# A change to a kernel

A Trainium2 kernel in raw Bass. Each change is traced through the code before it is run; then its result is given, and at the end why.

## The inputs

From the reference program:

~~~python
D_MODEL = 1024
BATCH = 1
SEQ = 512
DEPTH = 1
ATT_PATTERNS = ((128, 1), (512, 4), (2048, 16))
ATT_GROUPS = len(ATT_PATTERNS)
ATT_HEADS = 8
ATT_HEAD_DIM = 64
ATT_WIDTH = ATT_HEADS * ATT_HEAD_DIM
ATT_BLOCK = 128
RWKV_WIDTH = D_MODEL
RWKV_HEAD_DIM = 64
RWKV_HEADS = RWKV_WIDTH // RWKV_HEAD_DIM
DECAY_LORA = 64
AAA_LORA = 64
GATE_LORA = 160
D_FF = 2816
CONV_WIDTH = 3
N_BRANCHES = 2
ATT_IN = ATT_GROUPS * 3 * ATT_WIDTH
RWKV_IN = 3 * RWKV_WIDTH + DECAY_LORA + AAA_LORA + GATE_LORA
GATE_IN = N_BRANCHES * D_MODEL
N_IN = ATT_IN + RWKV_IN + GATE_IN
RMS_EPS = 1e-6
GN_EPS = 64e-5
CHUNK = 64
Q_BLOCK = 128
MLA_HEADS = 8
MLA_NOPE = 64
MLA_ROPE = 32
MLA_QK = MLA_NOPE + MLA_ROPE
MLA_V = 64
Q_LORA = 256
KV_LORA = 128
ROPE_BASE = 10000.0
CA_HEADS = 8
CA_HEAD_DIM = 64
LEFT_CHUNKS = 8
BAND = (LEFT_CHUNKS + 1) * CHUNK
MAX_REL = 256
MLA_WIDTH = MLA_HEADS * MLA_V
CA_WIDTH = CA_HEADS * CA_HEAD_DIM
N_GROUPS = 4
EXPERTS_PER_GROUP = 8
TOP_K = 2
EXPERT_FF = 256
def setup_inputs(seed=0):
    out = dict(first_inputs(seed))
    for name, value in second_inputs(seed + 1).items():
        if name != "x":
            out[name + "_2"] = value
    return out
def setup_inputs(seed=0):
    import zlib
    import numpy as np
    out = dict(_drawn_inputs(seed))
    spreads = {}
    factors = {'norm1_w': 2.967,
     'b_gate': 4.536,
     'w2': 7.34,
     'a0': 4.233,
     'k_k': 4.53,
     'k_a': 3.9,
     'lnx_w': 4.505,
     'lnx_b': 7.19,
     'conv_b': 3.769,
     'g_mix_2': 4.79,
     'g_q_2': 8.0,
     'g_kv_2': 8.0,
     'b_rg_2': 18.691,
     'b_re_2': 17.972,
     'g_final_2': 7.793,
     'g_ffn_2': 5.404}
    for name, (base, spread) in spreads.items():
        noise = np.random.default_rng([zlib.crc32(name.encode()), seed]).standard_normal(out[name].shape)
        drawn = base * np.exp(spread * noise) if base else spread * noise
        out[name] = __import__('jax').numpy.asarray(drawn.astype(out[name].dtype))
    for name, factor in factors.items():
        out[name] = (out[name] * factor).astype(out[name].dtype)
    return out
~~~

## The kernel

This version passes the check below. Parts that the changes do not touch are left out, as marked.

~~~python
from contextlib import ExitStack
import numpy as np
import concourse.bass as bass
from concourse import mybir
F32 = mybir.dt.float32
F32R = mybir.dt.float32r
I32 = mybir.dt.int32
ACT = mybir.ActivationFunctionType
ALU = mybir.AluOpType
AX = mybir.AxisListType
P = 128
T = 512
# ... lines 13 to 15 left out
SLOT = 2048
# ... lines 17 to 103 left out
        self.eng, self.sem, self.n, self.off = eng, sem, 0, 0
# ... lines 105 to 108 left out
    def done(self, ins):
        self.eng.wait_ge(self.sem, self(ins))
def build(nc, a, stop=99):
    with ExitStack() as ctx:
# ... lines 113 to 116 left out
        def sem(name):
            return ctx.enter_context(nc.semaphore(name))
        ring = sb("ring", [P, R, SLOT])
# ... lines 120 to 126 left out
        def area(at, *dims):
            n = int(np.prod(dims))
            v = arena[:, at:at + n]
            if len(dims) == 1:
                return v
            if len(dims) == 2:
                return v.rearrange("p (a b) -> p a b", b=dims[1])
            return v.rearrange("p (a b c) -> p a b c", b=dims[1], c=dims[2])
# ... lines 135 to 144 left out
        FIRST_W = [area(i * SLOT, KT, 256) for i in range(8 - FIRST_ON_PE)]
# ... lines 146 to 172 left out
        W1_HIGH = rounded("w1_high", offset_of["arena"] + 20224 * 4, 2, SLOT)
        H_LOW = rounded("h_low", offset_of["hT"], KT, T)
        W_HIGH = rounded("w_high", offset_of["arena"] + 23552 * 4, 2, SLOT)
        WO_HIGH = rounded("w_o_high", offset_of["arena"] + 4096 * 4, 2, SLOT)
# ... lines 177 to 181 left out
        W_LOW = rounded("w_low", offset_of["ring"], R, SLOT)
# ... lines 183 to 200 left out
        OUT_W_HIGH = ([rounded(f"w_small_{i}", offset_of["arena"] + (13824 + i * 1024) * 4, SLOT // 2)[:, :] for i in range(2)]
                      + [rounded(f"w_large_{i}", offset_of["arena"] + (16896 + i * SLOT) * 4, SLOT)[:, :] for i in range(2)])
# ... lines 203 to 212 left out
        def out_weight(i):
            m = FIRST["mla_out"] + 4 + i
            size = SLOT // 2 if i < 4 or (i < 12 and i % 2 == 1) else SLOT
# ... lines 216 to 218 left out
        IN2_W_HIGH = [rounded(f"in2_w_high_{i}", offset_of["arena"] + at * 4, SLOT)[:, :] for i, at in enumerate((18944, 20992, 14848, 28672))]
        def in2_weight(i):
            m = FIRST["in2"] + i
            size = SLOT // 2 if i == 2 else SLOT
            return m, IN2_W_HIGH[i if i < 2 else 2 + i % 2][:, 0:size], ring[:, m % R, 0:size], W_LOW[:, m % R, 0:size]
        H2T = area(4096, 4, D)
        H2_HIGH = rounded("h2_high", offset_of["hT"], 4, D)
        H2_LOW = rounded("h2_low", offset_of["arena"] + 4096 * 4, 4, D)
        PICKS = rounded("picks", offset_of["arena"] + 10240 * 4, 4, 4 * SLOTS)
        XE = [[area(at, 2, 4 * SLOTS) for at in (8192, 8704, 9216, 9728)], [area(at, 2, 4 * SLOTS) for at in (36864, 37376, 15872, 32768)]]
        SG, MH, MHT = area(11264, 256), area(11520, 256), area(11776, 2, 2 * SLOTS)
        YO = area(12288, 2, D)
        WR, BRT = area(12288, KT, 36), area(12576, 36)
        RL, LOGITS = area(12672, 4, 36), area(8192, T)
        rt_ = [area(12832 + 160 * i, 160) for i in range(12)]
        C2S = small[:, 88:96]
        mod2 = small[:, 96:144]
        rt_e = area(14880, 20)
        MCON = area(14912, 224)
        BEF, SLOT_NO, ROWS = MCON[:, 0:128], MCON[:, 128:192], MCON[:, 192:224]
        SEL, F1, F2 = [area(15136 + 128 * i_, 4, 32) for i_ in range(3)]
        RK, RM = area(15520, 4, 32), area(15648, 4, 36)
        NRD, SINK = area(15844, 4), area(15848, 12)
        IDX = area(15796, 8).bitcast(mybir.dt.uint32)
        WGT, ROW0, RANK2, RANK_IN, WGT_IN = [area(15804 + 8 * i_, 8) for i_ in range(5)]
# ... lines 244 to 249 stand in the diff
        SQUARES = area(16896, 4, T)
        RSTD_F = area(34304, T)
        NM, DEN = [small[:, at:at + 4].rearrange("p (a b) -> p a b", b=2) for at in (6, 10)]
        RD = small[:, 14:16]
        PK = small[:, 144:160].rearrange("p (a b c) -> p a b c", b=2, c=4)
        OMU, OKA, GAIN = small[:, 20:47], small[:, 48:56], small[:, 56:64]
        PLS = [small[:, 64:72], small[:, 72:80]]
        RSTD = sb("rstd", [P, T])[:, :]
        full = [sem(f"full{i}") for i in range(R)]
        half_done = sem("half_done")
        freed = {"A": sem("freed_by_act"), "D": sem("freed_by_dve")}
        act_link, dve_link, pool_link = sem("act_link"), sem("dve_link"), sem("pool_link")
        got_const, got_x, got_lora, got_g2, got_masks, got_x1 = [sem(n) for n in (
            "got_const", "got_x", "got_lora", "got_g2", "got_masks", "got_x1")]
        squared, summed, rooted, normed = sem("squared"), sem("summed"), sem("rooted"), sem("normed")
        first_full = [sem(f"first_block_loaded_{i}") for i in range(8 - FIRST_ON_PE)]
        first_summed, first_columned, first_scaled = sem("first_summed"), sem("first_columns_made"), sem("first_scaled")
        consts_made, columned = sem("consts_made"), sem("columns_made")
        ada_full, ada_used = [sem("ada_even_loaded"), sem("ada_odd_loaded")], sem("ada_used")
        scaled = sem("scaled")
        logged = sem("logarithm_made")
# ... lines 271 to 285 left out
            "scored", "masked", "peaked", "probbed", "turned", "turned_copied", "weighed", "outed", "diagonal_made")]
        squares_added = sem("squares_added")
        ADDED_AT = {1: 0, 2: KT - 1, 4: 3 * (KT - 1)}
        SQUARED_AT = {0: 0, 1: KT, 2: 2 * KT, 4: 4 * KT, 5: 5 * KT}
        norm_scaled, norm_applied = sem("norm_scaled"), sem("norm_applied")
        SCALED_AT, APPLIED_AT = {1: 0, 3: 8, 4: 16}, {1: 0, 3: 8, 2: 16, 4: 24}
        h_high, w_high, w_low = [sem(n) for n in ("h_high_made", "weights_high_made", "weights_low_made")]
        h1_high, h1_low, w_split, w1_high = [sem(n) for n in ("h1_high_made", "h1_low_made", "weights_split", "weights_cast")]
        convd, silud, hidd = sem("conv_scaled"), sem("silu_ready"), sem("hidden_ready")
        silu_c, got_bias, got_pos, got_router = sem("silu_c"), sem("got_bias"), sem("got_positions"), sem("got_router")
        bias_row, bias_out = sem("bias_row"), sem("bias_out")
        lat_sq, lat_sum, lat_root, lat_ready = [sem("latent_" + n) for n in ("squared", "summed", "rooted", "ready")]
        angled, rotated, band_ready = sem("angled"), sem("sines"), sem("band_ready")
        h2_high, h2_low = sem("h2_high_made"), sem("h2_low_made")
        logits_copied, logits_turned = sem("logits_copied"), sem("logits_turned")
        routed, route_exp, h2_made, h2_ready, selected, ranked, counted, rounds_ready, indexed = [sem(n) for n in (
            "logits_made", "route_exp", "h2_made", "h2_ready", "selected", "ranked", "counted", "rounds_ready", "indexed")]
        gu_done, down_made, placed, gathered, xe_ready, silu_m, mhid = [sem(n) for n in (
            "gate_up_done", "down_made", "placed", "gathered", "tokens_ready", "moe_silu", "moe_hidden")]
        expert_full = [sem("expert_" + n) for n in ("gate_even", "gate_odd", "up_even", "up_odd", "down_even", "down_odd")]
        second_full = [sem("second_" + n) for n in ("gate_even", "gate_odd", "up_even", "up_odd", "down_even", "down_odd")]
        hid_turned, hid_ready = sem("moe_hidden_turned"), sem("moe_hidden_ready")
# ... lines 308 to 313 stand in the diff
        out_scaled = sem("out_scaled")
        stored = sem("stored")
        HALVES = {"lora": (0, 3), "rkv": (0, 24), "rw_out": (8, 8), "qk": (12, 12), "v": (6, 6),
                  "at_gate": (8, 0), "at_out": (0, 8), "w_o": (0, 8), "up": (0, 44), "down": (0, 8),
                  "in2": (9, 8), "lat2": (14, 14), "mla_out": (8, 8), "band_out": (8, 8),
                  "w_out2": (0, 8), "moe": (0, 8)}
        BEFORE, na, nd = {}, 0, 0
        for ph, _k in PHASES:
            BEFORE[ph] = {"A": na, "D": nd}
            x_, y_ = HALVES.get(ph, (0, 0))
            na, nd = na + x_, nd + y_
        def full_value(m):
            up0, up1 = FIRST["up"], FIRST["up"] + 22
            ups = sum(1 for x in range(up0, min(m, up1 - 1) + 1) if x % R == m % R)
            return 16 * (m // R + 1 + ups)
        def drain_psum(pe, phase):
            for e in "AD":
                if BEFORE[phase][e]:
                    pe.wait_ge(freed[e], BEFORE[phase][e])
        def bc(v, n):
            return v.unsqueeze(2).broadcast_to([v.shape[0], v.shape[1], n])
# ... lines 335 to 347 left out
        def parts1(pair, i):
            qt, hp = pair
# ... lines 350 to 365 left out
        def parts_mla(pair, i):
            qt, hp = pair
# ... lines 368 to 372 left out
        def parts_band(pair, i):
            qt, hp = pair
# ... lines 375 to 386 left out
        def _(sp):
            for src, dst in ((a["consts"][:, 0:CONST_AT["near"][0]], const[:]), (a["cols"], cols[:])):
                sp.dma_start(dst, src).then_inc(got_const, 16)
            xv = a["x"].rearrange("(k p) t -> p k t", p=P)
            n = [0]
            def load(src, parts=P):
                m = n[0]
                n[0] += 1
                if m >= R:
                    sp.wait_ge(half_done, 2 * (m - R) + 2)
                size = src.shape[1] * src.shape[2]
                dst = ring[0:parts, m % R, 0:size].rearrange("p (k c) -> p k c", c=src.shape[2])
                sp.dma_start(dst, src).then_inc(full[m % R], 16)
            def wcols(w, c0, nc_=256):
                return w.rearrange("(k p) c -> p k c", p=P)[:, :, c0:c0 + nc_]
            def load_summed(i):
                sp.dma_start(FIRST_W[i], wcols(a["w_ada"], (FIRST_ON_PE + i) * 256)).then_inc(first_full[i], 16)
# ... lines 404 to 406 left out
            sp.dma_start(x_in, xv).then_inc(got_x, 16)
            for i in range(FIRST_ON_PE, len(FIRST_W)):
                load_summed(i)
            sp.dma_start(W2A2[0:64, :], a["w2"]).then_inc(got_lora, 16)
            sp.dma_start(W2A2[64:128, :], a["a2"]).then_inc(got_lora, 16)
            def load_ada(step):
                for i in ADA_STEPS[step]:
                    if i >= 2:
                        sp.wait_ge(ada_used, i - 1)
                    name, j = ("w_ada", 8 + i // 2) if i < 32 else ("w_ada_2", (i - 32) // 2)
                    rows = a[name].rearrange("(k p) c -> p k c", p=P)[:, i % 2 * 4:i % 2 * 4 + 4]
                    sp.dma_start(ADA_TILE[i % 2], rows[:, :, j * 256:j * 256 + 256]).then_inc(ada_full[i % 2], 16)
# ... lines 419 to 430 left out
            sp.wait_ge(made, 4 * NJOBS)
            sp.wait_ge(emptD, 4 * PER_QUAD["D"])
            sp.wait_ge(emptA, 4 * PER_QUAD["A"])
            sp.dma_start(G2[:, 0, :], a["g2"][0:128, :]).then_inc(got_g2, 16)
            sp.dma_start(G2[0:32, 1, :], a["g2"][128:160, :]).then_inc(got_g2, 16)
            for step in range(20):
                if step in (0, 6, 12, 16):
                    load(wcols(a["w_rwkv_out"], (0, 6, 12, 16).index(step) * 256))
                load_ada(step)
# ... lines 440 to 443 left out
            for i, c0 in enumerate(AFTER):
                load_ada(20 + i)
                load(wcols(a["w_in"], c0))
                if i == 3:
                    sp.wait_ge(half_done, 2 * FIRST["qk"])
                    sp.dma_start(masks, a["consts"][:, CONST_AT["near"][0]:CONST_AT["near"][0] + 1792]).then_inc(got_masks, 16)
# ... lines 450 to 453 left out
            for g in range(4):
                load(wcols(a["w_o"], g * 256))
                if g == 0:
                    sp.wait_ge(scored, SCORED[len(pairs)])
                    sp.dma_start(xT, xv).then_inc(got_x1, 16)
            upv = a["w_up"].rearrange("(k p) (g c) -> p g k c", p=P, g=2)
            first = n[0]
            def up_load(m, j):
                for g in range(2):
                    dst = ring[:, m % R, :].rearrange("p (g k c) -> p g k c", g=2, c=P)[:, g]
                    sp.dma_start(dst, upv[:, g, :, j]).then_inc(full[m % R], 8 * 2)
            with sp.Fori(0, 5) as i:
                for j in range(R):
                    m = first + j
                    sp.wait_ge(half_done, i * (2 * R) + (2 * (m - R) + 2))
                    up_load(m, bass.ds(i * (R * P) + j * P, P))
            for j in range(20, 22):
                m = first + j
                sp.wait_ge(half_done, 2 * (m - R) + 2)
                up_load(m, bass.ds(j * P, P))
# ... lines 474 to 491 left out
            for g in range(4):
                load(wcols(a["w_in_2"], 1952 + g * 256))
            for g in range(4):
                load(wcols(a["w_oa_2"], g * 256))
            for g in range(4):
                load(wcols(a["w_in_2"], 1952 + D + g * 256))
                load(wcols(a["w_ob_2"], g * 256))
            for g in range(4):
                load(wcols(a["w_out_2"], g * 256))
            if stop < 6:
                return
            gv = a["w_gate_2"].rearrange("e (p k) f -> p e k f", p=P)
            uv = a["w_up_2"].rearrange("e (p k) f -> p e k f", p=P)
            wd = a["w_down_2"].rearrange("e (k p) d -> p e k d", p=P)
            PARTS = ((0, gv, 256), (1, uv, 256), (2, wd, D))
            def expert_load(dst, w, c_, expert, signal):
                sp.dma_start(dst.rearrange("p (k c) -> p k c", c=c_),
                             w[:, expert].rearrange("p e k c -> p (e k) c")).then_inc(signal, 16)
            for part, w, c_ in PARTS:
                for e in range(2):
                    sp.wait_ge(half_done, 2 * (n[0] - R) + 2 * min(2 * part + e, R - 1) + 2)
                    expert_load(EXPERT_W[2 * part + e], w, c_, bass.ds(e, 1), expert_full[2 * part + e])
# ... lines 514 to 527 stand in the diff
                quad = sp.snap(q % 8, min_val=0, max_val=7)
                for j in range(2):
                    pair = q * 2 + j
                    for part, w, c_ in PARTS:
                        sp.wait_ge(*((gu_done, pair * 2 + 1), (gu_done, pair * 2 + 2), (down_made, pair + 1))[part])
                        for e in range(2):
                            expert_load(EXPERT_W[2 * part + e], w, c_, bass.ds(quad * 4 + (2 * j + e), 1), expert_full[2 * part + e])
            outv = a["out"].rearrange("(k p) t -> p k t", p=P)
            for k in range(0, KT, 2):
                sp.wait_ge(out_scaled, k + 2)
                sp.dma_start(outv[:, k:k + 2], hT[:, k:k + 2]).then_inc(stored, 16)
            sp.wait_ge(stored, 16 * 4)
        @block.tensor
        def _(pe):
            n = [0]
            def slot():
                m = n[0]
                n[0] += 1
                pe.wait_ge(full[m % R], full_value(m))
                return m
            def half(m, hf, bank, rhs, width=P, kts=KT, out=None, start=True, stop=True, inc=1, cols_=256, slot_=None):
                w = ring[:, m % R, 0:kts * cols_].rearrange("p (k c) -> p k c", c=cols_)
# ... lines 550 to 753 left out
            def columns_of(step):
                for i in ADA_STEPS[step] if step >= 0 else ():
# ... lines 756 to 1105 left out
            for tt in range(4):
                for t_ in range(tt + 1):
                    mm = pe.matmul(ps[:, 6, tt * 32:tt * 32 + 32], BEF if t_ == tt else ones, SEL[:, t_, :],
                                   start=(t_ == 0), stop=(t_ == tt))
            mm.then_inc(ranked, 1)
            for t_ in range(4):
                mm = pe.matmul(ps[:, 3, 0:32], ones, SEL[:, t_, :], start=(t_ == 0), stop=(t_ == 3))
            mm.then_inc(counted, 1)
            pe.wait_ge(h2_ready, 8)
            pe.wait_ge(rounds_ready, 1)
            rounds = pe.value_load(NRD[0:1, 0:1].bitcast(I32), min_val=1, max_val=T // SLOTS)
            def gather(k):
                for tt in range(4):
                    for i_, x_ in enumerate((H2_LOW, H2_HIGH)):
                        mm = pe.matmul(ps[:, k // 2 % 2, k % 2 * 256:k % 2 * 256 + 256], x_[:, tt, k * P:k * P + P], PICKS[:, tt, :],
                                       start=(tt == 0 and i_ == 0), stop=(tt == 3 and i_ == 1))
                if k % 2:
                    mm.then_inc(gathered, 1)
            pe.wait_ge(h2_low, 8)
            pe.wait_ge(placed, 4)
            for k in range(KT):
# ... lines 1127 to 1133 stand in the diff
                    for k in range(KT):
                        if j == 0 and part == 0 and k == 6:
# ... lines 1136 to 1142 stand in the diff
                                           start=(k == 0), stop=(k == KT - 1))
                    mm.then_inc(gu_done, 1)
                if j == 0:
                    pe.wait_ge(placed, step * 4 + 8)
                    gather(0)
                    gather(1)
                else:
                    pe.wait_ge(xe_ready, step * 4 + 5)
                    gather(4)
                pe.wait_ge(mhid, pair + 1)
                for f in range(2):
                    mm = pe.transpose(ps[:, 6, f * P:f * P + P], MH[:, f * P:f * P + P], ident)
                mm.then_inc(hid_turned, 1)
                if j == 0:
                    gather(2)
                    gather(3)
                else:
                    gather(5)
                pe.wait_ge(hid_ready, pair + 1)
                pe.wait_ge(copied["A"], pair + 1)
                pe.wait_ge(copied["D"], pair + 1)
                for e in range(2):
                    pe.wait_ge(full_[4 + e], loaded)
                for c in range(2):
                    for f in range(2):
                        for e in range(2):
                            w = weights[4 + e].rearrange("p (k c) -> p k c", c=D)
                            mm = pe.matmul(ps[e * SLOTS:(e + 1) * SLOTS, 4 + c, :], MHT[:, f, e * SLOTS:(e + 1) * SLOTS],
                                           w[:, f, c * 512:c * 512 + 512], start=(f == 0), stop=(f == 1))
                mm.then_inc(down_made, 1)
                if j:
# ... lines 1174 to 1187 stand in the diff
                for k in range(KT):
                    mm = pe.transpose(ps[:, MIX_BANK[k], tt * P:tt * P + P], GX[:, tt, k * P:k * P + P], ident)
                    if tt == 3:
                        mm.then_inc(mix_turned, 1)
            pe.wait_ge(freed["D"], BEFORE["moe"]["D"] + 1)
            norm_sum(5)
        @block.scalar
        def _(act):
            lg = Link(act, logged)
            act.wait_ge(got_const, 32)
            def norm_square(k, ready, value):
                act.wait_ge(ready, value)
                act.activation(hT[:, k, :], xT[:, k, :], ACT.Square).then_inc(squared, 1)
            def norm_apply(k_norm, gains, shifts):
                for k in range(KT):
                    act.wait_ge(norm_scaled, SCALED_AT[k_norm] + k + 1)
                    act.activation(hT[:, k, :], hT[:, k, :], ACT.Identity, scale=gains[:, k:k + 1],
                                   bias=shifts[:, k:k + 1]).then_inc(norm_applied, 1)
            def norm_root(k_norm):
                act.preload_act_table_set("natural_log_exp_and_others")
                act.wait_ge(summed, k_norm + 1)
                lg.done(act.activation(RSTD, ps[:, 6, :], ACT.Ln, scale=1.0 / D, bias=EPSC))
                act.activation(RSTD, RSTD, ACT.Exp, scale=-0.5, bias=ZERO).then_inc(rooted, 1)
# ... lines 1211 to 1242 left out
            for q in range(4):
# ... lines 1244 to 1262 left out
                for s in range(2):
                    act.wait_ge(cum, 2 * q + s + 1)
                    t_ = tmp[s]
                    act.activation(t_[7], t_[5], ACT.Exp, scale=-KAPPA).then_inc(decay, 1)
                    act.activation(t_[8], t_[5], ACT.Exp, scale=KAPPA).then_inc(decay, 1)
                    act.activation(t_[6], t_[6], ACT.Exp, scale=-KAPPA).then_inc(decay, 1)
                scale_own(2)
                for s in range(2):
                    act.wait_ge(emptD, job_emptied(q, JOB_AT["ssq", s])[1])
                    lg.done(act.activation(tmp[s][10], tmp[s][10], ACT.Ln, bias=ZERO))
                    act.activation(tmp[s][10], tmp[s][10], ACT.Exp, scale=-0.5, bias=ZERO).then_inc(decay, 1)
# ... lines 1274 to 1294 left out
            def y_roots(j):
# ... lines 1296 to 1300 left out
                act.activation(rs, rs, ACT.Exp, scale=-0.5, bias=ZERO).then_inc(y_root, 1)
# ... lines 1302 to 1359 left out
            def out_weight_high(i):
                if i >= 16:
                    return
                m, high, full_, _ = out_weight(i)
# ... lines 1364 to 1366 left out
                act.activation(high, full_, ACT.Copy).then_inc(out_w_high, 1)
            def high_piece(piece):
                act.activation(piece[1], piece[0], ACT.Copy).then_inc(piece_high, 1)
            def attend(u0, parts_of, prob, probT, gates_beside=False, split_beside=False):
                def exp(i, e):
# ... lines 1372 to 1375 left out
                    act.activation(p_, p_, ACT.Exp, scale=pt["scale"], bias=NM[:, i % 2, e:e + 1],
# ... lines 1377 to 1460 left out
            def up_col(tap, g, jj, cb):
                base = (COL_AT["conv_w"] + tap * 44 if tap < 3 else COL_AT["conv_b"]) + g * FT
                i = cb(jj)
                return cols[:, base + i:base + i + 1] if isinstance(i, int) else cols[:, bass.ds(i + base, 1)]
# ... lines 1465 to 1486 left out
            def in2_weight_high(i):
                if i >= 9:
                    return
                m, high, full_, _ = in2_weight(i)
# ... lines 1491 to 1493 left out
                act.activation(high, full_, ACT.Copy).then_inc(in2_w_high, 1)
# ... lines 1495 to 1504 left out
            act.activation(RSTD, RSTD, ACT.Exp, scale=-0.5, bias=ZERO).then_inc(rooted, 1)
# ... lines 1506 to 1518 left out
            act.activation(RSTD_F, RSTD_F, ACT.Exp, scale=-0.5, bias=ZERO).then_inc(rooted, 1)
# ... lines 1520 to 1541 left out
            act.activation(LRT, LRT, ACT.Exp, scale=-0.5, bias=ZERO).then_inc(lat_root, 2)
# ... lines 1543 to 1562 left out
            for g in range(4):
                for hf in range(2):
                    i = 2 * g + hf
                    act.wait_ge(half_done, 2 * FIRST["band_out"] + 4 * g + hf + 1)
                    if i >= 2:
                        act.wait_ge(freed["D"], BEFORE["band_out"]["D"] + i - 1)
                    elif i == 0:
                        act.wait_ge(freed["D"], BEFORE["band_out"]["D"])
                    act.activation(gate2[:, i % 2, :], ps[:, i % 2, :], ACT.Sigmoid, bias=ZERO).then_inc(freed["A"], 1)
                out_weight_high(6 + 2 * g)
                for k in range(2 * g - 2, 2 * g) if g else ():
                    high_piece(M2_PIECES[k])
                out_weight_high(7 + 2 * g)
            for k in range(6, 8):
                act.wait_ge(freed["D"], BEFORE["band_out"]["D"] + k + 1)
                high_piece(M2_PIECES[k])
            out_weight_high(14)
            for k in range(KT):
                norm_square(k, freed["D"], BEFORE["w_out2"]["D"] + k + 1)
                if k == 1:
                    out_weight_high(15)
            norm_root(4)
# ... lines 1585 to 1596 stand in the diff
                    act.activation(H2_HIGH[:, tt, hf * 512:hf * 512 + 512], H2T[:, tt, hf * 512:hf * 512 + 512],
                                   ACT.Copy).then_inc(h2_high, 1)
            act.activation(SINK[:, 0:1], ZERO, ACT.Copy).then_inc(copied["A"], 1)
            for b in range(2):
                act.activation(SINK[:, 2 + b:3 + b], ZERO, ACT.Copy).then_inc(y_stored[b], 16)
            act.wait_ge(rounds_ready, 1)
            rounds = act.value_load(NRD[0:1, 0:1].bitcast(I32), min_val=1, max_val=T // SLOTS)
            ybuf = a["y_scratch"].rearrange("(e t) d -> t e d", t=2 * SLOTS)
            def tokens(value, par, quarter):
                act.wait_ge(gathered, value)
                act.activation(XE[par][quarter].rearrange("p k s -> p (k s)"), ps[:, quarter % 2, :], ACT.Copy).then_inc(xe_ready, 1)
            for quarter in range(4):
                tokens(quarter + 1, 0, quarter)
            with act.Fori(0, rounds) as r:
                with act.Fori(0, 4) as i:
                    for par, j in ((0, 0), (0, 1), (1, 0), (1, 1)):
                        pair = r * 16 + i * 4 + (2 * par + j)
                        quarters = r * 32 + i * 8 + (4 * par + 5)
                        act.wait_ge(gu_done, pair * 2 + 3)
                        act.activation(SG, ps[:, 2, 0:256], ACT.Silu).then_inc(silu_m, 1)
                        tokens(quarters + 2 * j, 1 - par, 2 * j)
                        if j == 0:
                            tokens(quarters + 1, 1 - par, 1)
                        act.wait_ge(down_made, pair + 2)
                        act.wait_ge(y_stored[j], r * 128 + i * 32 + (16 * par + 16))
                        act.activation(YO[:, j, 0:512], ps[:, 4, :], ACT.Copy).then_inc(copied["A"], 1)
                        act.wait_ge(copied["A"], pair + 2)
                        act.wait_ge(copied["D"], pair + 2)
                        act.dma_start(ybuf[:, bass.ds(i * 4 + (2 * par + j), 1), :].rearrange("t e d -> t (e d)"),
                                      YO[:, j, :]).then_inc(y_stored[j], 16)
                        if j:
                            tokens(quarters + 3, 1 - par, 3)
# ... lines 1629 to 1634 left out
        def _(pool):
# ... lines 1636 to 1661 left out
                pool.tensor_tensor(W_LOW[:, slot_, 0:size], ring[:, slot_, 0:size], W_HIGH[:, d % 2, 0:size].bitcast(F32),
                                   ALU.subtract).then_inc(w_low, 1)
            if stop < 5:
                return
            pool.wait_ge(half_done, 2 * FIRST["in2"])
            pool.wait_ge(freed["D"], BEFORE["in2"]["D"])
            pool.dma_start(BROW[0:8, 255:640], a["rel_reversed"][:, 0:385]).then_inc(bias_row, 16)
            pool.dma_start(CH, a["consts"][:, CONST_AT["chunked"][0]:CONST_AT["chunked"][0] + T]).then_inc(got_pos, 16)
            pool.dma_start(ANG[:, 3, :].bitcast(I32), a["positions"].partition_broadcast(P)).then_inc(got_pos, 16)
            pool.wait_ge(bias_row, 16)
            pool.tensor_copy(BROW[0:8, 0:255], BROW[0:8, 255:256].broadcast_to([8, 255])).then_inc(pool_link, 1)
            pool.wait_ge(pool_link, 1)
            pool.dma_start(a["bias_scratch"][:, 0:16, :], BROW[0:8, :].unsqueeze(1).broadcast_to([8, 16, 640])).then_inc(bias_out, 16)
            pool.wait_ge(bias_out, 16)
            for i in range(8):
                pool.dma_start(BT[16 * i:16 * i + 16], bass.AP(a["bias_scratch"].tensor, 127 - 16 * i, [[639, 16], [P * 640, 8], [1, T]])).then_inc(got_bias, 16)
            if stop < 6:
                return
            pool.wait_ge(half_done, 2 * FIRST["w_out2"])
            pool.wait_ge(freed["D"], BEFORE["w_out2"]["D"])
            pool.dma_start(WR[:, :, 0:4], a["w_rg_2"].rearrange("(k p) c -> p k c", p=P)).then_inc(got_router, 16)
# ... lines 1683 to 1688 stand in the diff
                pool.wait_ge(indexed, r + 1)
                for b in range(2):
                    pool.wait_ge(y_stored[b], r * 128 + 144)
                pool.tensor_tensor(SINK[:, 10:11], ZERO, ZERO, ALU.add).then_inc(round_held, 1)
                for tt in range(4):
                    for w in range(2):
                        pool.indirect_dma_start(GY[:, 2 * tt + w, :], None, a["y_scratch"],
                                                bass.IndirectOffsetOnAxis(ap=IDX[:, 2 * tt + w:2 * tt + w + 1], axis=0)).then_inc(fetched[tt], 16)
                pool.wait_ge(round_held, r + 1)
        @block.vector
        def _(dve):
            lk = Link(dve, dve_link)
            tt, ts, stt = dve.tensor_tensor, dve.tensor_scalar, dve.scalar_tensor_tensor
            lk(dve.memset(EPSC, EPS))
            lk(dve.memset(GNC, GN_EPS))
            lk(dve.memset(EPS_SQUARED, EPS * EPS))
            dve.memset(ZERO, 0.0).then_inc(dve_link, 1)
            lk.n += 1
            dve.wait_ge(dve_link, lk.n)
            dve.wait_ge(got_const, 32)
            lk.done(tt(WEIGHED, col("norm_f_w", 0, 8), col("norm_f_w", 0, 8), ALU.mult))
            lk.done(ts(OMU, col("mu", 0, 27), -1.0, 1.0, ALU.mult, ALU.add))
# ... lines 1711 to 1721 left out
            def ada_rest(step):
                for i in ADA_STEPS[step]:
# ... lines 1724 to 1913 left out
            def out_weight_low(i):
                if i >= 16:
                    return
                _, high, full_, low = out_weight(i)
                dve.wait_ge(out_w_high, i + 1)
                tt(low, full_, high.bitcast(F32), ALU.subtract).then_inc(out_w_low, 1)
# ... lines 1920 to 1996 left out
            def in2_weight_low(i):
                if i >= 9:
                    return
                _, high, full_, low = in2_weight(i)
                dve.wait_ge(in2_w_high, i + 1)
                tt(low, full_, high.bitcast(F32), ALU.subtract).then_inc(in2_w_low, 1)
# ... lines 2003 to 2031 left out
            def up_slot(jj, cb, lbase):
# ... lines 2033 to 2044 left out
                high, low = ((HID_HIGH[:, i, :], HID_LOW[0][:, i, :]) if isinstance(i, int) else
                             [v.rearrange("p a t -> p (a t)") for v in (HID_HIGH[:, bass.ds(i, 1), :], HID_LOW[1][:, bass.ds(i - 2, 1), :])])
# ... lines 2047 to 2051 left out
            def up_col(tap, g, jj, cb):
                base = COL_AT["conv_w"] + tap * 44 + g * FT
                i = cb(jj)
                return cols[:, base + i:base + i + 1] if isinstance(i, int) else cols[:, bass.ds(i + base, 1)]
# ... lines 2056 to 2204 left out
            first_max(O2, SCR8, E2, M2, 8)
            ex = rt_e.rearrange("p (t k) -> p t k", k=5)
            lk.done(tt(ex[:, :, 0:4], LG, bc(GM, 4), ALU.subtract))
            tt(ex[:, :, 4], M2, M1, ALU.subtract).then_inc(route_exp, 1)
            dve.wait_ge(route_exp, 2)
            red(GS, ex[:, :, 0:4], ALU.add)
            W1, W2 = rt_[9][:, 0:4], rt_[9][:, 4:8]
            lk.done(ts(W1, ex[:, :, 4], 1.0, None, ALU.add))
            lk.done(tt(W1, W1, GS, ALU.mult))
            lk.done(dve.reciprocal(W1, W1))
            lk.done(tt(W2, W1, ex[:, :, 4], ALU.mult))
            for tt_ in range(4):
                lk.done(dve.tensor_copy(WGT[:, 2 * tt_:2 * tt_ + 1], W1[:, tt_:tt_ + 1]))
                lk.done(dve.tensor_copy(WGT[:, 2 * tt_ + 1:2 * tt_ + 2], W2[:, tt_:tt_ + 1]))
            for F_, O_ in ((F1, O1), (F2, O2)):
                for tt_ in range(4):
                    lk.done(tt(F_[:, tt_].rearrange("p (g e) -> p g e", e=8), bc(OG[:, tt_], 8), rep(O_[:, tt_], 4), ALU.mult))
            tt(SEL, F1, F2, ALU.add).then_inc(selected, 1)
            def low_tokens(hf):
                for tt_ in range(4):
                    dve.wait_ge(h2_high, 4 * hf + tt_ + 1)
# ... lines 2226 to 2231 stand in the diff
            lk.done(dve.tensor_reduce(NRD[:, 1:2], ps[:, 3, 0:32], AX.X, ALU.max))
            lk.done(ts(NRD[:, 1:2], NRD[:, 1:2], 1.0 / SLOTS, (SLOTS - 1.0) / SLOTS - 0.5 + 0.5 / SLOTS, ALU.mult, ALU.add))
            lk.done(ts(NRD[:, 1:2], NRD[:, 1:2], ROUND, -ROUND, ALU.add, ALU.add))
            dve.tensor_copy(NRD[:, 0:1].bitcast(I32), NRD[:, 1:2]).then_inc(rounds_ready, 1)
            far = 4096.0
            lk.done(stt(RM[:, :, 0:32], SEL, -far, RK, ALU.mult, ALU.add))
            lk.done(ts(RM[:, :, 0:32], RM[:, :, 0:32], far, None, ALU.add))
            lk.done(ts(RM[:, :, 32:36], RM[:, :, 0:4], -float(SLOTS), None, ALU.add))
            ts(SINK[:, 4:5], ZERO, 1.0, None, ALU.add).then_inc(copied["D"], 1)
            ts(SINK[:, 6:7], ZERO, 1.0, None, ALU.add).then_inc(down_made, 1)
            ts(SINK[:, 8:9], ZERO, 1.0, None, ALU.add).then_inc(gu_done, 2)
            def place(col_, which):
                rank_ = RM[:, :, col_:col_ + 1] if isinstance(col_, int) else RM[:, :, bass.ds(col_, 1)]
                tt(PICKS[:, :, which * SLOTS:(which + 1) * SLOTS], SLOT_NO.unsqueeze(1).broadcast_to([P, 4, SLOTS]),
# ... lines 2246 to 2259 stand in the diff
                dve.wait_ge(half_mixed, r * 4 + (tt_ + 1))
                stt(GX[:, tt_, :], GY[:, 2 * tt_ + 1, :], WGT_IN[:, 2 * tt_ + 1:2 * tt_ + 2], GX[:, tt_, :],
                    ALU.mult, ALU.add).then_inc(mixed[tt_], 1)
            with dve.Fori(0, rounds) as r:
                ts(RANK_IN, RANK2, 0.0, SLOTS - 1.0, ALU.max, ALU.min).then_inc(round_link, 1)
                dve.wait_ge(round_link, r * 5 + 1)
                tt(IDX, RANK_IN, ROW0, ALU.add).then_inc(indexed, 1)
                tt(WGT_IN, RANK_IN, RANK2, ALU.is_equal).then_inc(round_link, 1)
                dve.wait_ge(round_link, r * 5 + 2)
                tt(WGT_IN, WGT_IN, WGT, ALU.mult).then_inc(round_link, 1)
                ts(RANK2, RANK2, -float(SLOTS), None, ALU.add).then_inc(round_link, 1)
                with dve.Fori(0, 8) as i:
                    for j in range(2):
                        pair = r * 16 + i * 2 + j
                        if j == 0:
                            dve.wait_ge(gathered, r * 32 + i * 4 + 4)
                            for which in range(4):
                                place(i * 4 + (4 + which), which)
                        dve.wait_ge(gu_done, pair * 2 + 4)
                        dve.wait_ge(silu_m, pair + 1)
                        tt(MH, ps[:, 3, 0:256], SG, ALU.mult).then_inc(mhid, 1)
                        dve.wait_ge(hid_turned, pair + 1)
                        dve.tensor_copy(MHT.rearrange("p f s -> p (f s)"), ps[:, 6, 0:256]).then_inc(hid_ready, 1)
                        dve.wait_ge(down_made, pair + 2)
                        dve.wait_ge(y_stored[j], r * 128 + i * 16 + 16)
                        dve.tensor_copy(YO[:, j, 512:D], ps[:, 5, :]).then_inc(copied["D"], 1)
                dve.wait_ge(placed, r * 32 + 36)
# ... lines 2287 to 2292 stand in the diff
                    if tt_ >= 1:
                        mix_second(r, tt_ - 1)
                mix_second(r, 3)
            for k in range(KT):
                dve.wait_ge(mix_turned, k + 1)
                stt(xT[:, k, :], ps[:, MIX_BANK[k], :], mod2[:, 40 + k:41 + k], xT[:, k, :], ALU.mult, ALU.add).then_inc(freed["D"], 1)
            dve.wait_ge(rooted, 6)
            for k in range(KT):
                stt(hT[:, k, :], xT[:, k, :], col("g_final_2", k), RSTD, ALU.mult, ALU.mult).then_inc(out_scaled, 1)
def kernel(**inputs):
    import numpy as _np
    import concourse.bacc as _bacc
    from concourse import mybir as _mybir
    from concourse.bass_utils import run_bass_kernel_spmd as _run
    arrays = layout({k: _np.asarray(v) for k, v in inputs.items()})
    nc = _bacc.Bacc("TRN2", target_bir_lowering=False, num_devices=1)
    aps = {}
    for name, v in arrays.items():
        aps[name] = nc.dram_tensor(f"in_{name}", v.shape, _mybir.dt.from_np(v.dtype), kind="ExternalInput").ap()
    aps["out"] = nc.dram_tensor("out_0", (D, T), F32, kind="ExternalOutput").ap()
    aps["y_scratch"] = nc.dram_tensor("y_scratch", (32 * SLOTS, D), F32, kind="Internal").ap()
# ... lines 2314 to 2348 left out
~~~

## The check

Each version is built for the chip and then run in the instruction-level simulator with its race detector on. The run must end, and the outputs must be finite and agree with the reference within bounds. A version can fail by a data race, a semaphore race, a deadlock, NaN or inf, wrong values, a read of memory that it has not written, or a refusal by the build. The simulator fills memory that was never written with NaN and refuses most reads of bytes that still belong to an earlier tile. The race detector takes semaphore waits and drains, with what follows from them, as order. Queue order serves between TensorE's matmuls and transposes, except in the row-tile case below; on another engine it does not order a compute instruction's write after an earlier compute instruction's read, whatever the distance. It also counts as data races, when nothing orders them, two engines on one PSUM bank and 32-partition quadrant, reads included; two matmuls from different row tiles of one tiling mode into one bank and quadrant; and two Pool instructions in which different Q7 cores both read or both write the same 16 partitions, the cores being counted from each operand's start partition. A wait on an engine's compute instruction covers its earlier compute instructions. Most reads of SBUF or PSUM bytes last written under another tensor's name are refused, padding included.

## Change 1, to the kernel above

~~~diff
--- before.py
+++ after.py
@@ -244,6 +244,7 @@
         GY, GX = area(16384, 8, D), area(24576, 4, D)
         EXPERT_W = [ring[:, (FIRST["moe"] + i) % R, :] for i in range(R)] + [area(28672 + i * SLOT, SLOT) for i in range(2)]
         SECOND_W = [area(at + i * SLOT, SLOT) for at, count in ((16384, 4), (32768, 2)) for i in range(count)]
+        THIRD_GATE = [area(24576 + i * SLOT, SLOT) for i in range(2)]
         EPSC, GNC, ZERO, ONE, ZSINK = [small[:, i:i + 1] for i in range(5)]
         EPS_SQUARED = small[:, 16:17]
         WEIGHED = small[:, 80:88]
@@ -308,6 +309,7 @@
         copied = {"A": sem("result_by_act"), "D": sem("result_by_dve")}
         y_stored = [sem("results_stored_even"), sem("results_stored_odd")]
         fetched = [sem(f"fetched{i}") for i in range(4)]
+        mix_cleared, third_full = sem("mix_cleared"), sem("third_gate_loaded")
         mixed = [sem(f"mixed_{i}") for i in range(4)]
         MIX_BANK = (6, 0, 1, 2, 3, 4, 5, 7)
         mix_turned, round_link, half_mixed, round_held = [sem(n) for n in ("mix_turned", "round_link", "half_mixed", "round_held")]
@@ -514,14 +516,16 @@
             for part, w, c_ in PARTS:
                 for e in range(2):
                     expert_load(SECOND_W[2 * part + e], w, c_, bass.ds(2 + e, 1), second_full[2 * part + e])
-            for part, w, c_ in PARTS:
-                sp.wait_ge(*((gu_done, 3), (gu_done, 4), (down_made, 2))[part])
-                for e in range(2):
-                    expert_load(EXPERT_W[2 * part + e], w, c_, bass.ds(4 + e, 1), expert_full[2 * part + e])
-            for part, w, c_ in PARTS:
-                sp.wait_ge(*((gu_done, 7), (gu_done, 8), (down_made, 4))[part])
-                for e in range(2):
-                    expert_load(EXPERT_W[2 * part + e], w, c_, bass.ds(6 + e, 1), expert_full[2 * part + e])
+            for e in range(2):
+                expert_load(THIRD_GATE[e], gv, 256, bass.ds(4 + e, 1), third_full)
+            sp.wait_ge(gu_done, 3)
+            for e in range(2):
+                expert_load(EXPERT_W[e], gv, 256, bass.ds(6 + e, 1), expert_full[e])
+            for pair in (2, 3):
+                for part, w, c_ in PARTS[1:]:
+                    sp.wait_ge(*((gu_done, 4 * pair - 4), (down_made, 2 * pair - 2))[part - 1])
+                    for e in range(2):
+                        expert_load(EXPERT_W[2 * part + e], w, c_, bass.ds(2 * pair + e, 1), expert_full[2 * part + e])
             sp.wait_ge(rounds_ready, 1)
             rounds = sp.value_load(NRD[0:1, 0:1].bitcast(I32), min_val=1, max_val=T // SLOTS)
             with sp.Fori(2, rounds * 8) as q:
@@ -1127,7 +1131,7 @@
                 if k in (4, 6):
                     pe.wait_ge(xe_ready, k // 2 - 1)
                 gather(k)
-            def expert_pair(step, j, par, pair, weights, full_, loaded):
+            def expert_pair(step, j, par, pair, weights, full_, loaded, gate_loaded):
                 if j == 0:
                     pe.wait_ge(xe_ready, step * 4 + 3)
                 for part in range(2):
@@ -1136,7 +1140,7 @@
                             pe.wait_ge(xe_ready, step * 4 + 4)
                         for e in range(2):
                             if k == 0:
-                                pe.wait_ge(full_[2 * part + e], loaded)
+                                pe.wait_ge(full_[2 * part + e], loaded if part else gate_loaded)
                             w = weights[2 * part + e].rearrange("p (k c) -> p k c", c=256)
                             mm = pe.matmul(ps[e * SLOTS:(e + 1) * SLOTS, 2 + part, 0:256],
                                            XE[par][k // 2][:, k % 2, (2 * j + e) * SLOTS:(2 * j + e + 1) * SLOTS], w[:, k, :],
@@ -1174,14 +1178,15 @@
                     pe.wait_ge(xe_ready, step * 4 + 6)
                     gather(6)
                     gather(7)
-            expert_pair(0, 0, 0, 0, EXPERT_W, expert_full, 16)
-            expert_pair(0, 1, 0, 1, SECOND_W, second_full, 16)
-            for j in range(2):
-                expert_pair(1, j, 1, 2 + j, EXPERT_W, expert_full, 32 + 16 * j)
+            expert_pair(0, 0, 0, 0, EXPERT_W, expert_full, 16, 16)
+            expert_pair(0, 1, 0, 1, SECOND_W, second_full, 16, 16)
+            expert_pair(1, 0, 1, 2, THIRD_GATE + EXPERT_W[2:], [third_full] * 2 + expert_full[2:], 32, 32)
+            expert_pair(1, 1, 1, 3, EXPERT_W, expert_full, 48, 32)
             with pe.Fori(1, rounds * 4) as q:
                 for par in range(2):
                     for j in range(2):
-                        expert_pair(q * 2 + par, j, par, q * 4 + (2 * par + j), EXPERT_W, expert_full, q * 64 + (32 * par + 16 * j))
+                        expert_pair(q * 2 + par, j, par, q * 4 + (2 * par + j), EXPERT_W, expert_full, q * 64 + (32 * par + 16 * j),
+                                    q * 64 + (32 * par + 16 * j - 16))
             pe.wait_ge(xe_ready, rounds * 32 + 4)
             for tt in range(4):
                 pe.wait_ge(mixed[tt], rounds)
@@ -1585,12 +1590,12 @@
             norm_apply(4, GAIN, mod2[:, 24:32])
             if stop < 6:
                 return
-            act.wait_ge(route_exp, 1)
-            act.activation(rt_e, rt_e, ACT.Exp).then_inc(route_exp, 1)
             for g in range(8):
                 act.wait_ge(h2_made, g + 1)
                 act.activation(H2T[:, g // 2, :].rearrange("s (k p) -> s p k", k=KT)[:, g % 2 * 64:g % 2 * 64 + 64, :],
                                ps[:, 4 + g % 2, :].rearrange("s (p k) -> s p k", k=KT), ACT.Copy).then_inc(h2_ready, 1)
+            act.wait_ge(route_exp, 1)
+            act.activation(rt_e, rt_e, ACT.Exp).then_inc(route_exp, 1)
             act.wait_ge(h2_ready, 8)
             for hf in range(2):
                 for tt in range(4):
@@ -1683,6 +1688,8 @@
             pool.dma_start(WR[:, :, 4:36], a["w_re_2"].rearrange("(k p) c -> p k c", p=P)).then_inc(got_router, 16)
             pool.dma_start(MCON, a["consts"][:, CONST_AT["before"][0]:NCONST]).then_inc(got_router, 16)
             pool.dma_start(BRT, a["b_router"].partition_broadcast(P)).then_inc(got_router, 16)
+            pool.wait_ge(gu_done, 7)
+            pool.memset(GX, 0.0).then_inc(mix_cleared, 1)
             pool.wait_ge(rounds_ready, 1)
             rounds = pool.value_load(NRD[0:1, 0:1].bitcast(I32), min_val=1, max_val=T // SLOTS)
             with pool.Fori(0, rounds) as r:
@@ -2226,6 +2233,7 @@
                     tt(H2_LOW[:, tt_, hf * 512:hf * 512 + 512], H2T[:, tt_, hf * 512:hf * 512 + 512],
                        H2_HIGH[:, tt_, hf * 512:hf * 512 + 512].bitcast(F32), ALU.subtract).then_inc(h2_low, 1)
             low_tokens(0)
+            low_tokens(1)
             dve.wait_ge(ranked, 1)
             dve.wait_ge(counted, 1)
             lk.done(dve.tensor_copy(RK, ps[:, 6, 0:128].rearrange("p (t e) -> p t e", e=32)))
@@ -2246,14 +2254,12 @@
                    rank_.broadcast_to([P, 4, SLOTS]), ALU.is_equal).then_inc(placed, 1)
             for which in range(4):
                 place(which, which)
-            low_tokens(1)
             two = lambda ap: ap.rearrange("p (t w) -> p t w", w=2)
             for w, F_ in enumerate((F1, F2)):
                 lk.done(tt(SEL, F_, RK, ALU.mult))
                 red(two(RANK2)[:, :, w], SEL, ALU.add)
                 lk.done(tt(F_, F_, rep(ROWS, 4), ALU.mult))
                 red(two(ROW0)[:, :, w], F_, ALU.add)
-            lk.done(dve.memset(GX, 0.0))
             dve.wait_ge(rounds_ready, 1)
             rounds = dve.value_load(NRD[0:1, 0:1].bitcast(I32), min_val=1, max_val=T // SLOTS)
             def mix_second(r, tt_):
@@ -2287,6 +2293,7 @@
                 ts(RM, RM, -float(SLOTS), None, ALU.add).then_inc(round_link, 1)
                 dve.wait_ge(round_link, r * 5 + 5)
                 for tt_ in range(4):
+                    dve.wait_ge(mix_cleared, 1)
                     dve.wait_ge(fetched[tt_], r * 32 + 32)
                     stt(GX[:, tt_, :], GY[:, 2 * tt_, :], WGT_IN[:, 2 * tt_:2 * tt_ + 1], GX[:, tt_, :],
                         ALU.mult, ALU.add).then_inc(half_mixed, 1)
~~~

### Trace

1. The hunks, in order.
 - `THIRD_GATE` names arena words 24576 to 28671 as two slots.
 - New semaphores `mix_cleared` and `third_full`.
 - SP loads the pair 2 gates (experts 4, 5) into `THIRD_GATE` with no new wait, the pair 3 gates into `EXPERT_W[0:2]`, then up and down for pairs 2 and 3.
 - `expert_pair` gains `gate_loaded`, and its callers change.
 - ACT runs the `rt_e` exponential after the eight H2T copies.
 - Pool clears GX after `gu_done` 7.
 - DVE runs `low_tokens(1)` earlier, drops its GX memset, and waits for `mix_cleared`.

2. Space. `GX = area(24576, 4, D)` covers 24576..28671, exactly `THIRD_GATE`. GY and the first four `SECOND_W` slots end at 24575. `EXPERT_W[4:6]` begin at 28672, and the last two `SECOND_W` slots are 32768..36863. No bytes are added. A gate holds 8*256 = 2048 words, so each slot is filled in full and PE reads it under the arena's own name.

3. Who held 24576..28671 when SP writes it? `W_HIGH` covers 23552..27647 from earlier phases. The last SP wait before these loads uses `2 * (n[0] - R) + 2 * min(2 * part + e, R - 1) + 2`, which for the last item equals 2*n[0]: every ring half through w_out2 is consumed. PE had to wait for high and low operands, so operand producers and readers lie behind it. Printed work after w_out2 uses hT, xT, 4096..8192, 8192..8703, 10240..15860 and small tiles; none touches the range. Norm scratch code and parts of the areas are left out, so an unseen late user cannot be excluded. On printed lines this closes.

4. Counts of `gu_done`. DVE adds 2 first; pair p's gate then gives 3+2p and its up gives 4+2p. Can PE increments come before DVE's 2? Pair 0 waits for `xe_ready`, which needs `gathered`, which needs `placed` 4, issued after DVE's increment. DVE's later RM-dependent `placed` increments are on the same queue, and a wait on them covers earlier instructions. Values are therefore unambiguous.

5. SP trips. `wait_ge(gu_done, 3)`: pair 0's gate has been read, so `EXPERT_W[0:2]` may take pair 3. Pair 2 up: 4*2-4 = 4, pair 0's up. Pair 2 down: 2*2-2 = 2, DVE's 1 plus pair 0. Pair 3 up: 8, pair 2's up. Pair 3 down: 4, pair 2's down. In the loop, q=2, j=0 is pair 4: gate waits 9 (pair 3's gate), up 10, down 5. Last trips advance by the same two per pair. Every overwrite follows its reader.

6. Arrival counts. `third_full` gets 16+16, and PE waits for 32, the full total, so two DMAs sharing it cannot satisfy it partially. The Trainium skill's DMA page says only the full increment means landed, and warns about in-flight sharing; here the wait takes both whole. Gates in `expert_full[0]`: 16 for pair 0, 32 for pair 3, 48 for pair 4. PE uses 16, third_full 32, then 32, then q*64-16 = 48 at q=1. Middle: q=1, par=1, j=0 is pair 6, wait 80, and the loads give 16*(6-1) = 80. Last with rounds=4: q=15, pair 63, wait 960+48-16 = 992 = 16*62. Up and down: pair 2 32, pair 3 48, pair 4 64, matching `loaded`. The list `[third_full] * 2 + expert_full[2:]` has six entries, as `weights` does. A wait with a register expression and a negative constant has a like form in `bass.ds(i - 2, 1)`.

7. Could SP and PE lock? Pair 2 needs its up, released by pair 0, and down, released by pair 0. The pair 3 gate load is released by pair 0 too. Pair 3's up needs pair 2 only. The chain moves forward.

8. Pool's `wait_ge(gu_done, 7)` is pair 2's gate, whose last matmul carries the increment, after all `THIRD_GATE` reads. The memset is SBUF fp32, legal on Pool, over 128 partitions; DMA landing is ordered through PE's `third_full` wait. Does pair 2 need Pool? Its tokens come from DVE `placed`, PE gathers and ACT copies; its stores come from ACT. None needs Pool in the rounds loop. Pool's indirect loads write GY, not GX. DVE waits for `mix_cleared` 1 before its first GX read, in every round, and the value stays 1. The later rounds keep the sums, since the clear happens once.

9. ACT's reorder. Could H2T copies run before something they relied on `route_exp` 1 to order? They write 4096..8191; DVE's router work sits in 8192 and up, and `h2_made` orders PE. H2_HIGH overwrites hT, which logits matmuls read; both `route_exp` 1 and `h2_ready` 8 still stand before it. Could there be a cycle? DVE waits for `route_exp` 2, so ACT must first receive eight `h2_made`. If PE waited for `selected` before its transposes, a deadlock would follow. The transposes and that wait stand in left-out lines; the printed part only shows `ranked` directly afterwards. The fill of banks 4 and 5 needs hT and `h2_ready`, and nothing printed makes such a cycle.

10. `low_tokens(1)` waits for `h2_high` 5 to 8. ACT makes all eight without waiting for rank or count, so no cycle. Each H2_LOW slice overwrites H2T bytes already read by ACT and by that same elementwise instruction. PE still waits for `h2_low` 8.

11. The removed `lk.done(memset)` also waited for earlier DVE work. ROW0's last reduction: the next reader is `tt(IDX, RANK_IN, ROW0)`, behind `round_link` r*5+1, whose instruction follows the reduction and covers it. RANK2's reduction is covered by the `lk.done` on F_. `place` before `tt(SEL, ...)`: place reads RM and SLOT_NO, while SEL's reader `stt` had a `lk.done` and PE's readers had `ranked` and `counted`. These close.

12. Forecast. The riskiest new access is Pool's clear of GX over `THIRD_GATE`; `pool.wait_ge(gu_done, 7)` and `dve.wait_ge(mix_cleared, 1)` close it on both sides. What remains is in unseen lines: a late user of 24576..28671 and PE's order around `selected`. The printed lines point to a pass.

Verdict before the run: it passes the check (chance of passing: 80 in 100).

### Result

The version passed the check. It also gave the right result on a Trainium2 chip.

## Why change 1 passed

A near version failed with a semaphore race:

~~~text
SemaphoreRace: PE (I-12369) waits for semaphore $228 second_gate_even >= 16, which can be met by SP (I-559) (incremented it to 16) and also by SP (I-565) (incremented it to 32): on hardware the wait may pass after either.
~~~

From that version to this one:

~~~diff
--- before.py
+++ after.py
@@ -310,5 +310,5 @@
         y_stored = [sem("results_stored_even"), sem("results_stored_odd")]
         fetched = [sem(f"fetched{i}") for i in range(4)]
-        mix_cleared = sem("mix_cleared")
+        mix_cleared, third_full = sem("mix_cleared"), sem("third_gate_loaded")
         mixed = [sem(f"mixed_{i}") for i in range(4)]
         MIX_BANK = (6, 0, 1, 2, 3, 4, 5, 7)
@@ -518,5 +518,5 @@
                     expert_load(SECOND_W[2 * part + e], w, c_, bass.ds(2 + e, 1), second_full[2 * part + e])
             for e in range(2):
-                expert_load(THIRD_GATE[e], gv, 256, bass.ds(4 + e, 1), second_full[e])
+                expert_load(THIRD_GATE[e], gv, 256, bass.ds(4 + e, 1), third_full)
             sp.wait_ge(gu_done, 3)
             for e in range(2):
@@ -1181,5 +1181,5 @@
             expert_pair(0, 0, 0, 0, EXPERT_W, expert_full, 16, 16)
             expert_pair(0, 1, 0, 1, SECOND_W, second_full, 16, 16)
-            expert_pair(1, 0, 1, 2, THIRD_GATE + EXPERT_W[2:], second_full[0:2] + expert_full[2:], 32, 32)
+            expert_pair(1, 0, 1, 2, THIRD_GATE + EXPERT_W[2:], [third_full] * 2 + expert_full[2:], 32, 32)
             expert_pair(1, 1, 1, 3, EXPERT_W, expert_full, 48, 32)
             with pe.Fori(1, rounds * 4) as q:
@@ -1591,10 +1591,10 @@
             if stop < 6:
                 return
-            act.wait_ge(route_exp, 1)
-            act.activation(rt_e, rt_e, ACT.Exp).then_inc(route_exp, 1)
             for g in range(8):
                 act.wait_ge(h2_made, g + 1)
                 act.activation(H2T[:, g // 2, :].rearrange("s (k p) -> s p k", k=KT)[:, g % 2 * 64:g % 2 * 64 + 64, :],
                                ps[:, 4 + g % 2, :].rearrange("s (p k) -> s p k", k=KT), ACT.Copy).then_inc(h2_ready, 1)
+            act.wait_ge(route_exp, 1)
+            act.activation(rt_e, rt_e, ACT.Exp).then_inc(route_exp, 1)
             act.wait_ge(h2_ready, 8)
             for hf in range(2):
@@ -2234,4 +2234,5 @@
                        H2_HIGH[:, tt_, hf * 512:hf * 512 + 512].bitcast(F32), ALU.subtract).then_inc(h2_low, 1)
             low_tokens(0)
+            low_tokens(1)
             dve.wait_ge(ranked, 1)
             dve.wait_ge(counted, 1)
@@ -2254,5 +2255,4 @@
             for which in range(4):
                 place(which, which)
-            low_tokens(1)
             two = lambda ap: ap.rearrange("p (t w) -> p t w", w=2)
             for w, F_ in enumerate((F1, F2)):
~~~

The weak point is the two `THIRD_GATE` loads. SP issues them straight after the `SECOND_W` loads, with no wait between.

In the near version they incremented `second_full[e]`, which the pair 1 gate loads also increment. PE's pair 1 wait for 16 could then be met by either load. The message names this: `second_gate_even >= 16` "can be met by SP (I-559)" and by "SP (I-565)", which took it to 32. This is the message's rule, and the Trainium skill's DMA page gives the chip hazard: with two DMAs in flight on one semaphore, partial counts from the later one can fill an earlier wait. The near version's outcome on a chip is not run.

Here both third gates increment `third_full`. Its only waits are for 32, the whole total, so neither load can stand in for the other. `second_full[e]` keeps one increment and one wait for 16.

Reuse of `expert_full` holds otherwise. `sp.wait_ge(gu_done, 3)` puts the pair 3 gate load after PE's wait for 16. The up and down loads of pair 3 follow `gu_done` 8 and `down_made` 4, both signalled after PE's waits for 32.

The shared bytes are closed by `pool.wait_ge(gu_done, 7)` and `dve.wait_ge(mix_cleared, 1)`.

The trace in hindsight. The forecast was right. Step 6 decided it: it counted 16+16 on `third_full` against waits for 32. It did not ask whether the new loads could meet the pair 1 wait on `second_full`; the separate semaphore answers that. Step 5 has one false phrase, "Last trips advance by the same two per pair": `gu_done` thresholds rise by two, but the `down_made` threshold, `pair + 1`, rises by one. Steps 3 and 9 rested on left-out lines. Step 3's list of areas used after w_out2 is also incomplete: it omits most of the `XE` areas (8704 to 10239, 15872, 32768, 36864 and 37376), though none of them touches words 24576 to 28671, so its conclusion stands. The pass shows no checked conflict over words 24576 to 28671 and no deadlock from moving the exponential behind the H2T copies.

To carry over. When prefetch DMAs are added with no wait after earlier loads, check that they do not increment a semaphore on which a consumer still waits for the earlier, smaller count. Two loads may share a semaphore if every wait on it asks for their full total.
